# A change to a kernel

A Trainium2 kernel in raw Bass. Each change is traced through the code before it is run; then its result is given, and at the end why.

## The inputs

From the reference program:

~~~python
D_MODEL = 1024
BATCH = 1
SEQ = 1024
DEPTH = 1
D_MIX = D_MODEL
D_SSM = D_MIX // 2
SSM_GROUP = 16
N_SSM_GROUPS = D_SSM // SSM_GROUP
SSM_STATE = 64
N_DIR = 2
DT_MIN = 1e-3
DT_MAX = 1e-1
N_HEADS = 8
QK_NOPE_DIM = 64
QK_ROPE_DIM = 32
V_HEAD_DIM = 64
D_ATTN = N_HEADS * V_HEAD_DIM
Q_LORA_RANK = 256
KV_LORA_RANK = 128
ROPE_THETA = 10000.0
Q_BLOCK = 128
D_IN = D_SSM + Q_LORA_RANK + KV_LORA_RANK + QK_ROPE_DIM
N_EXPERTS = 64
TOP_K = 6
N_EXPERT_GROUPS = 8
TOPK_GROUPS = 4
D_EXPERT = 256
N_SHARED = 1
ROUTED_SCALE = 2.5
EXPERT_BLOCK = 128
DEEPNORM_ALPHA = (2 * DEPTH) ** 0.25
DEEPNORM_BETA = (8 * DEPTH) ** -0.25
LN_EPS = 1e-5
RMS_EPS = 1e-6
kernel_name = "hybrid_s5_mla_moe_deepnorm_encoder"
~~~

The reference program's inputs, by name, type and shape:

~~~text
x: float32 [1, 1024, 1024]
w_in: float32 [1, 1024, 928]
lam_re: float32 [1, 2, 32, 64]
lam_im: float32 [1, 2, 32, 64]
log_dt: float32 [1, 2, 32]
b_re: float32 [1, 2, 32, 64, 16]
b_im: float32 [1, 2, 32, 64, 16]
c_re: float32 [1, 2, 32, 16, 64]
c_im: float32 [1, 2, 32, 16, 64]
d_skip: float32 [1, 512]
w_glu: float32 [1, 512, 512]
b_glu: float32 [1, 512]
q_norm_g: float32 [1, 256]
w_uq: float32 [1, 256, 768]
kv_norm_g: float32 [1, 128]
w_ukv: float32 [1, 128, 1024]
w_o: float32 [1, 1024, 1024]
ln1_g: float32 [1, 1024]
ln1_b: float32 [1, 1024]
w_router: float32 [1, 1024, 64]
router_bias: float32 [1, 64]
we_gate: float32 [1, 64, 1024, 256]
we_up: float32 [1, 64, 1024, 256]
we_down: float32 [1, 64, 256, 1024]
ws_gate: float32 [1, 1024, 256]
ws_up: float32 [1, 1024, 256]
ws_down: float32 [1, 256, 1024]
ln2_g: float32 [1, 1024]
ln2_b: float32 [1, 1024]
~~~

## The kernel

This version passes the check below. Parts that the changes do not touch are left out, as marked.

~~~python
import math
from contextlib import ExitStack
import concourse.bass as bass
from concourse import mybir
f32 = mybir.dt.float32
i32 = mybir.dt.int32
u32 = mybir.dt.uint32
ALU = mybir.AluOpType
ACT = mybir.ActivationFunctionType
AX = mybir.AxisListType
P = 128
D = 1024
SEQ = 1024
T = 8
NC = SEQ // T
KD = D // P
D_SSM = 512
G = 32
CH = 16
# ... lines 20 to 27 left out
N_EXPERTS = 64
TOP_K = 6
EGROUPS = 8
TOP_GROUPS = 4
F = 256
KF = F // P
QD = 32
NQ = P // QD
DQUART = D // NQ
RING = 4
OVER = SEQ * TOP_K // P
# ... lines 39 to 41 left out
COLS = OVER + N_EXPERTS
# ... lines 43 to 49 left out
def makers(nc, ctx, stage, held=None, side=None):
    def sb(name, shape, dt):
        return ctx.enter_context(nc.sbuf_tensor(f"{stage}_{name}", shape, dt, side=side))
    def ps(name, shape):
        return ctx.enter_context(nc.psum_tensor(f"{stage}_{name}", shape, f32))
    def sem(name):
        held.append(nc.alloc_semaphore(name=f"{stage}_{name}"))
        return held[-1]
# ... lines 58 to 75 left out
    def __init__(self, eng, sem, base=0):
        self.eng, self.sem, self.base, self.n = eng, sem, base, 0
    def link(self, ins):
        self.n += 1
        ins.then_inc(self.sem, 1)
        self.eng.wait_ge(self.sem, self.base + self.n)
# ... lines 82 to 106 left out
def persistent(nc, ctx, k):
    sb, _, _ = makers(nc, ctx, "all")
# ... lines 109 to 123 left out
    k.part = const[:, C_PART:C_PART + 1]
# ... lines 125 to 132 left out
    k.pick_d = nc.dram_tensor("pick_d", (TOP_K * SEQ, D), f32).ap()
# ... lines 134 to 137 left out
def project(nc, k):
    DG = 2 * G
# ... lines 140 to 142 left out
    with ExitStack() as ctx:
        sb, ps, sem = makers(nc, ctx, "proj", k.held)
# ... lines 145 to 154 left out
        p_x = ps("p_x", [P, 2, KD, P])
# ... lines 156 to 161 left out
        u_done, u_read, scaled, c_turned, cT_read, own = sem("u_done"), sem("u_read"), sem("scaled"), sem("c_turned"), sem("cT_read"), sem("own")
# ... lines 163 to 173 left out
        b1 = sb("b1", [P, DG, CH], f32)
        b2 = sb("b2", [P, DG, CH], f32)
# ... lines 176 to 184 left out
        block = ctx.enter_context(nc.Block())
        @block.sync
        def _(sp):
# ... lines 188 to 216 left out
        def _(pe):
            def turn_x(t):
# ... lines 219 to 222 left out
                for half in range(2):
                    for q in range(4):
                        kk = half * 4 + q
# ... lines 226 to 277 left out
        def _(act):
# ... lines 279 to 303 left out
        def _(dve):
# ... lines 305 to 416 left out
def attention(nc, k):
    SCALE = DQ ** -0.5
    with ExitStack() as ctx:
        sb, ps, sem = makers(nc, ctx, "att", k.held)
# ... lines 421 to 427 left out
        bias = sb("bias", [P, 2], f32)
# ... lines 429 to 444 left out
        block = ctx.enter_context(nc.Block())
        @block.sync
        def _(sp):
            def load(h, u):
                sp.dma_start(wq[:, u], k.w_uq[0].rearrange("(k p) n -> p k n", p=P)[:, :, bass.ds(h * DQ, DQ)]).then_inc(w_in[u], 16)
                sp.dma_start(wkv[:, u, :], k.w_ukv[0][:, bass.ds(h * (NOPE + DV), NOPE + DV)]).then_inc(w_in[u], 16)
            load(0, 0)
            load(1, 1)
            with sp.Fori(1, HEADS // 2) as hh:
                for u in range(2):
                    h = hh * 2 + u
                    sp.wait_ge(part_done, (h - 1) * len(PARTS))
                    load(h, u)
        @block.tensor
        def _(pe):
# ... lines 460 to 466 left out
            def part(h, u, i, nth_weights=None, first=False):
# ... lines 468 to 525 left out
        def _(act):
# ... lines 527 to 538 left out
            def head(hh, u, following):
                h = hh * 2 + u
                for t in range(T):
# ... lines 542 to 548 left out
                    nc.scalar.activation(prT[:, t % 2, 4:8, :], p_t[:, 4:8, :], ACT.Copy).then_inc(pT_act, 1)
# ... lines 550 to 557 left out
        def _(dve):
# ... lines 559 to 567 left out
            def top(ch, h, t):
                dve.wait_ge(scored, h * T + (t + 1))
                ch.link(nc.vector.tensor_reduce(nmax[:, t % 2:t % 2 + 1], p_s[:, t % 2, :], AX.X, ALU.max, negate=True))
                nc.vector.tensor_scalar(bias[:, t % 2:t % 2 + 1], nmax[:, t % 2:t % 2 + 1], SCALE, None, ALU.mult).then_inc(biased, 1)
# ... lines 572 to 590 left out
            dve.sem_inc(o_read, 1)
# ... lines 592 to 600 left out
def s5_scan(nc, k):
    GB = 8
    NG = 2 * GB
    S = T + 1
    with ExitStack() as ctx:
        sb, ps, sem = makers(nc, ctx, "ssm", k.held)
# ... lines 607 to 630 left out
        p_y = ps("p_y", [P, 2, 4, NC])
# ... lines 632 to 636 left out
        block = ctx.enter_context(nc.Block())
        NBATCH = G // GB
        @block.sync
        def _(sp):
            sp.sem_inc(y_out, 1)
            uv = k.u_d.rearrange("(g c) (j n) -> j c g n", c=CH, j=T)
            for j in range(T):
                sp.dma_start(U[j * CH:(j + 1) * CH, :, :], uv[j]).then_inc(u_in, 16)
            yv = k.ys_d.rearrange("(g c) (j n) -> j c g n", c=CH, j=T)
            with sp.Fori(0, NBATCH) as b:
                sp.wait_ge(ka_done, b + 1)
                for j in range(T):
                    sp.dma_start(kt[j * CH:(j + 1) * CH, :, :],
                                 ka[:, :, T - 1 - j:2 * T - 1 - j, :].rearrange("c g l d -> c g (l d)")).then_inc(kt_in, 16)
                sp.wait_ge(y_kept, b * 2 + 2)
                for j in range(T):
                    sp.dma_start(yv[j][:, bass.ds(b * GB, GB), :], ysb[j * CH:(j + 1) * CH, :, :]).then_inc(y_out, 16)
            sp.wait_ge(y_out, 16 * T * NBATCH + 1)
        @block.tensor
        def _(pe):
# ... lines 657 to 708 left out
        def _(act):
            with act.Fori(0, NBATCH) as b:
                for x in range(4):
                    act.wait_ge(vs_turned, b * 4 + x + 1)
                    nc.scalar.activation(w_in[:, 4 * x:4 * x + 4, 0:P], p_w[:, :, :], ACT.Copy)
                    nc.scalar.activation(w_in[:, 4 * x:4 * x + 4, P:3 * N], p_w[:, :, 0:N], ACT.Copy).then_inc(win_done, 1)
                for d in range(2):
                    act.wait_ge(ph_done, b * 2 + d + 1)
                    nc.scalar.activation(fr[:, 1], fr[:, 0], ACT.Abs).then_inc(abs_done, 1)
                    nc.scalar.activation(sin_t[:, d * GB:(d + 1) * GB, :], fr[:, 0], ACT.Sin, scale=k.sgn2pi)
                    act.wait_ge(abs_done, b * 2 + d + 1)
                    nc.scalar.activation(cos_t[:, d * GB:(d + 1) * GB, :], fr[:, 1], ACT.Sin, scale=-6.2831850, bias=k.half_pi).then_inc(tab_done, 1)
                for x in range(2):
                    act.wait_ge(k_done, b * 4 + x + 1)
                    nc.scalar.activation(ka[:, x * 4:x * 4 + 4, 0:T, :], (p_k, p_w)[x][0:CH, :, :].rearrange("c g (l d) -> c g l d", d=CH),
                                         ACT.Copy).then_inc(k_kept, 1)
                act.wait_ge(y_out, b * 16 * T + 1)
                for half in range(2):
                    act.wait_ge(y_done, b * 2 + half + 1)
                    nc.scalar.activation(ysb[:, half * 4:half * 4 + 4, :], p_y[:, half], ACT.Copy).then_inc(y_kept, 1)
        @block.vector
        def _(dve):
# ... lines 731 to 762 left out
            with dve.Fori(0, NBATCH) as b:
# ... lines 764 to 769 left out
                def tables(d):
# ... lines 771 to 776 left out
                    tt(fr[:, 0], fr[:, 0], rnd, ALU.subtract).then_inc(own_p, 1)
                    dve.wait_ge(own_p, b * 2 + d + 2)
                    dve.sem_inc(ph_done, 1)
                def edges(d):
# ... lines 781 to 783 left out
                    combine(ed1[:, d * GB:(d + 1) * GB], pw[:, 0], pw[:, 1], k.e1[:, dg, :], k.c2[:, dg, :], ALU.subtract, S).then_inc(ed_done, 1)
# ... lines 785 to 787 left out
                for d in range(2):
                    dg = bass.ds(b * GB + d * G, GB)
                    pw = k.pb[:, :, dg, 1:S] if d == 0 else k.pw[:, :, dg, 0:T]
                    combine(vs[:, d * GB:(d + 1) * GB], pw[:, 0], pw[:, 1], k.b1[:, dg, :], k.b2[:, dg, :], ALU.add, T).then_inc(vs_done, 1)
# ... lines 792 to 802 left out
                dve.sem_inc(ka_done, 1)
# ... lines 804 to 806 left out
def s5_gate(nc, k):
    GELU = 2.0 * math.sqrt(2.0 / math.pi)
    with ExitStack() as ctx:
        sb, ps, sem = makers(nc, ctx, "glu", k.held)
# ... lines 811 to 820 left out
        block = ctx.enter_context(nc.Block())
        @block.sync
        def _(sp):
            for m in range(4):
                rows = slice(m * P, (m + 1) * P)
                sp.dma_start(y[:, m, :], k.ys_d[rows, :]).then_inc(yu_in[m], 16)
                sp.dma_start(u[:, m, :], k.u_d[rows, :]).then_inc(yu_in[m], 16)
            sp.dma_start(w[:, :, :], k.w_glu[0].rearrange("(k p) n -> p k n", p=P)).then_inc(w_in, 16)
            sp.dma_start(k.mix_w[:, :, :], k.w_o[0].rearrange("(k p) n -> p k n", p=P)).then_inc(k.mix_w_in, 16)
            sp.dma_start(k.ws_gu[:, :, 0:F], k.ws_gate[0].rearrange("(p k) n -> p k n", k=KD)).then_inc(k.ws_in, 16)
            sp.dma_start(k.ws_gu[:, :, F:2 * F], k.ws_up[0].rearrange("(p k) n -> p k n", k=KD)).then_inc(k.ws_in, 16)
            sp.dma_start(k.ws_dn[:, :, :], k.ws_down[0].rearrange("(k p) n -> p k n", p=P)).then_inc(k.ws_in, 16)
        @block.scalar
        def _(act):
            for m in range(4):
                rows = slice(m * P, (m + 1) * P)
                act.dma_start(skip[:, m:m + 1], k.d_skip[0, rows].rearrange("(p o) -> p o", o=1)).then_inc(skip_in, 16)
            for m in range(4):
                rows = slice(m * P, (m + 1) * P)
                act.dma_start(bg[:, m:m + 1], k.b_glu[0, rows].rearrange("(p o) -> p o", o=1)).then_inc(bg_in, 16)
            for m in range(4):
                act.wait_ge(cub, m + 1)
                nc.scalar.activation(sg[:, m, :], k.sT[:, m, :], ACT.Sigmoid, scale=GELU).then_inc(sig, 1)
            act.wait_ge(bg_in, 64)
            for m in range(4):
                act.wait_ge(z_done, 2 * m + 2)
                act.wait_ge(s_done, 4)
                nc.scalar.activation(sg[:, m, :], p_z[:, m, :], ACT.Sigmoid, bias=bg[:, m:m + 1]).then_inc(z_sig, 1)
        @block.tensor
        def _(pe):
            pe.wait_ge(w_in, 16)
            for kk in range(4):
                pe.wait_ge(s_done, kk + 1)
                for m in range(4):
                    for half in range(2):
                        last = nc.tensor.matmul(p_z[:, m, half * 512:(half + 1) * 512], w[:, kk, m * P:(m + 1) * P],
                                                k.sT[:, kk, half * 512:(half + 1) * 512], start=(kk == 0), stop=(kk == 3))
                        if kk == 3:
                            last.then_inc(z_done, 1)
        @block.vector
        def _(dve):
# ... lines 862 to 876 left out
            dve.wait_ge(z_done, 8)
# ... lines 878 to 889 stand in the diff
    one = bass.ds(expert, 1)
    eng.dma_start(gate_up[:, 0, :], k.we_gate[0].rearrange("e (p k) f -> e p (k f)", k=KD)[one].rearrange("e p w -> (e p) w")).then_inc(k.gu_in[slot], 16)
    eng.dma_start(gate_up[:, 1, :], k.we_up[0].rearrange("e (p k) f -> e p (k f)", k=KD)[one].rearrange("e p w -> (e p) w")).then_inc(k.gu_in[slot], 16)
    eng.dma_start(down[:, :], k.we_down[0].rearrange("e (p k) n -> e p (k n)", k=KF)[one].rearrange("e p w -> (e p) w")).then_inc(k.dn_in[slot], 16)
def mix_norm_route(nc, k):
    with ExitStack() as ctx:
        sb, ps, sem = makers(nc, ctx, "mix", k.held)
        w_o = k.mix_w
        w_r = sb("w_r", [P, KD, N_EXPERTS], f32)
        r_bias = sb("r_bias", [P, N_EXPERTS], f32)
        g1 = sb("g1", [P, D], f32)
        b1 = sb("b1", [P, D], f32)
# ... lines 902 to 904 left out
        mv = sb("mv", [P, 2, 2], f32)
        std = sb("std", [P, 2], f32)
        rstd = sb("rstd", [P, 1], f32)
# ... lines 908 to 921 left out
        k.x1T = sb("x1T", [P, KD, SEQ], f32)
# ... lines 923 to 932 left out
        where_i = sb("where_i", [P, 2], i32)
# ... lines 934 to 938 left out
        p_m = ps("p_m", [P, 2, D])
        p_x = ps("p_x", [P, KD, P])
        p_o = ps("p_o", [P, 512])
        p_log = ps("p_log", [P, 512])
        p_rank, p_log = p_o[:, 0:N_EXPERTS], p_log[:, 0:N_EXPERTS]
# ... lines 944 to 950 stand in the diff
        x_turned, xT_act, logits = sem("x_turned"), sem("xT_act"), sem("logits")
        score_done, member_done, ranked, rank_read, own = sem("score_done"), sem("member_done"), sem("ranked"), sem("rank_read"), sem("own")
        gu_done, sig_done, h_done = sem("gu_done"), sem("sig_done"), sem("h_done")
        block = ctx.enter_context(nc.Block())
        @block.sync
        def _(sp):
            sp.dma_start(g1[:, :], k.ln1_g.to_broadcast([P, D])).then_inc(ln_in, 16)
            sp.dma_start(b1[:, :], k.ln1_b.to_broadcast([P, D])).then_inc(ln_in, 16)
            sp.dma_start(w_r[:, :, :], k.w_router[0].rearrange("(p k) n -> p k n", k=KD)).then_inc(wr_in, 16)
# ... lines 960 to 964 left out
            for t in range(T):
                sp.wait_ge(x1_done, t + 1)
# ... lines 967 to 970 left out
            sp.dma_start(k.over_expert[0:1, :], k.expert_d[0:OVER].rearrange("(o p) -> o p", o=1)).then_inc(expert_in, 16)
            sp.wait_ge(scattered, 16 * T * TOP_K)
            sp.dma_start(entries[OVER:COLS, :, :].rearrange("b s o -> b (s o)"),
                         k.slot_d[0:N_EXPERTS * P, :].rearrange("(b s) o -> b (s o)", s=P)).then_inc(main_in, 16)
            for t in range(T):
                sp.wait_ge(x1_out[t], 16)
# ... lines 977 to 1000 stand in the diff
                                         k.slot_d.rearrange("(b s) o -> b (s o)", s=P),
                                         bass.IndirectOffsetOnAxis(ap=where_i[0:OVER, 1:2], axis=0)).then_inc(over_in, 16)
        @block.tensor
        def _(pe):
# ... lines 1005 to 1028 left out
            def turn_x(t):
                pe.wait_ge(x1_done, t + 1)
                for half in range(2):
                    for q in range(4):
                        kk = half * 4 + q
                        last = nc.tensor.transpose(p_x[:, kk, :], k.x[:, t, kk::KD], k.ident)
                    last.then_inc(x_turned, 1)
            def route(t):
# ... lines 1037 to 1041 left out
                for kk in range(KD):
                    last = nc.tensor.matmul(p_log, k.x1T[:, kk, t * P:(t + 1) * P], w_r[:, kk, :], start=(kk == 0), stop=(kk == KD - 1))
                last.then_inc(logits, 1)
            def rank(t):
                pe.wait_ge(member_done, t + 1)
# ... lines 1047 to 1051 left out
            turn_o(0)
            turn_o(1)
# ... lines 1054 to 1065 stand in the diff
                    turn_o(t + 3)
                if t + 2 < T:
# ... lines 1068 to 1083 stand in the diff
                nc.tensor.transpose(p_x[:, NQ + c, 0:COLS], entries[:, :, 1 + c], k.ident[0:COLS, 0:COLS])
            pe.wait_ge(spread_done, 1)
            for g in range(NQ):
                last = nc.tensor.transpose(p_x[:, g, 0:COLS], spread[:, g, :, :].rearrange("b q i -> b (q i)"), k.ident[0:COLS, 0:COLS])
            last.then_inc(table_turned, 1)
        @block.scalar
        def _(act):
            def keep_oT(t):
                act.wait_ge(o_turned, t + 1)
                nc.scalar.activation(oT[:, t % 2, :, :].rearrange("p k t -> p (k t)"), p_o[:, :], ACT.Copy).then_inc(oT_done, 1)
            def deviation(t):
                act.wait_ge(var_done, t + 1)
                nc.scalar.activation(std[:, t % 2:t % 2 + 1], mv[:, t % 2, 1:2], ACT.Sqrt).then_inc(std_done, 1)
            def gate(n):
                act.wait_ge(gu_done, n + 1)
                if n >= 2:
                    act.wait_ge(h_done, n - 1)
                nc.scalar.activation(sig[:, n % 2, :], p_m[:, n % 2, 0:512], ACT.Sigmoid).then_inc(sig_done, 1)
# ... lines 1102 to 1105 left out
            for t in range(T):
                act.wait_ge(x_turned, 2 * t + 2)
                nc.scalar.activation(k.x1T[:, :, t * P:(t + 1) * P], p_x[:, :, :], ACT.Copy).then_inc(xT_act, 1)
# ... lines 1109 to 1117 left out
            gate(3)
        @block.vector
# ... lines 1120 to 1125 stand in the diff
                    cols = slice(half * 512, (half + 1) * 512)
                    dve.wait_ge(mixed, 2 * t + half + 1)
                    nc.vector.scalar_tensor_tensor(r[:, cols], k.x[:, t, cols], ALPHA, p_m[:, t % 2, cols], ALU.mult, ALU.add).then_inc(mix_read, 1)
                dve.wait_ge(mix_read, 2 * t + 2)
                nc.vector.bn_stats(stats[:, 0, :], r[:, 0:512])
                ch.link(nc.vector.bn_stats(stats[:, 1, :], r[:, 512:D]))
# ... lines 1132 to 1143 stand in the diff
                ch.link(nc.vector.tensor_tensor(choice[:, :], sc, r_bias[:, :], ALU.add))
                for g in range(EGROUPS):
# ... lines 1146 to 1163 left out
                nc.vector.tensor_reduce(member[:, t % 2, :], hot[:, :, :].rearrange("p k e -> p e k"), AX.X, ALU.add).then_inc(member_done, 1)
# ... lines 1165 to 1170 left out
            def place(t):
                dve.wait_ge(ranked, t + 1)
                nc.vector.tensor_tensor(hots[:, :, :], hot[:, :, :], p_rank.unsqueeze(1).to_broadcast([P, TOP_K, N_EXPERTS]),
                                        ALU.mult).then_inc(rank_read, 1)
                dve.wait_ge(rank_read, t + 1)
                ch.link(nc.vector.tensor_reduce(rank[:, :], hots[:, :, :], AX.X, ALU.add))
                ch.link(nc.vector.tensor_scalar(level[:, :], rank[:, :], 1.0 / P, 0.5 / P - 0.5, ALU.mult, ALU.add))
                ch.link(nc.vector.tensor_scalar(level[:, :], level[:, :], ROUND, ROUND, ALU.add, ALU.subtract))
                ch.link(nc.vector.scalar_tensor_tensor(rank[:, :], level[:, :], float(P * (N_EXPERTS - 1)), rank[:, :], ALU.mult, ALU.add))
                ch.link(nc.vector.scalar_tensor_tensor(rank[:, :], k.picked[:, t, :], float(P), rank[:, :], ALU.mult, ALU.add))
                nc.vector.tensor_copy(k.dest[:, t * TOP_K:(t + 1) * TOP_K], rank[:, :]).then_inc(dest_done, 1)
            def hidden(n):
                out = k.s_hT[:, n % KF, n // KF * 512:(n // KF + 1) * 512]
                dve.wait_ge(sig_done, n + 1)
                ch.link(nc.vector.tensor_tensor(out, sig[:, n % 2, :], p_m[:, n % 2, 0:512], ALU.mult))
                nc.vector.tensor_tensor(out, out, p_m[:, n % 2, 512:D], ALU.mult).then_inc(h_done, 1)
# ... lines 1187 to 1193 left out
            dve.wait_ge(blank_done, 1)
            norm(0)
# ... lines 1196 to 1201 stand in the diff
                if t == 0:
# ... lines 1203 to 1213 stand in the diff
                ch.link(nc.vector.scalar_tensor_tensor(over[:, :], p_rank, float(P * m), over[:, :], ALU.is_gt, ALU.add))
            ch.link(nc.vector.tensor_tensor_scan(over_end[:, :], k.ones[:, 0:N_EXPERTS], over[:, :], 0.0, ALU.mult, ALU.add))
            ch.link(nc.vector.tensor_scalar(le[:, :], over_end[:, :], k.part, None, ALU.is_le))
# ... lines 1217 to 1220 left out
            ch.link(nc.vector.scalar_tensor_tensor(where[:, 2:3], where[:, 2:3], -1.0, k.part, ALU.mult, ALU.add))
# ... lines 1222 to 1225 left out
            hidden(2)
            dve.wait_ge(main_in, 16)
            dve.wait_ge(over_in, 16)
# ... lines 1229 to 1237 stand in the diff
    E = N_EXPERTS
    with ExitStack() as ctx:
        sb, ps, sem = makers(nc, ctx, "moe", k.held)
        k.moe_gu = [sb(f"gu{e}", [P, 2, KD * F], f32) for e in range(RING)]
        k.moe_dn = [sb(f"dn{e}", [P, KF * D], f32) for e in range(RING)]
        k.gu_in = [sem(f"gu_in{e}") for e in range(RING)]
        k.dn_in = [sem(f"dn_in{e}") for e in range(RING)]
        xg = sb("xg", [P, 2, NQ, DQUART], f32)
        x1_quarters = k.x1_d.rearrange("n (q w) -> (n q) w", q=NQ)
        xgT = sb("xgT", [P, 2, KD, P], f32)
        sig = sb("sig", [P, 2, F], f32)
        gs = sb("gs", [P, 2, F], f32)
# ... lines 1250 to 1258 stand in the diff
        p_s = ps("p_s", [P, 2, 512])
        xg_in = [sem(f"xg_in{u}") for u in range(2)]
        y_out = sem("y_out")
        x_turned = sem("x_turned")
        gu_done = sem("gu_done")
# ... lines 1264 to 1269 left out
        y_dve = sem("y_dve")
        y_act = sem("y_act")
        idx_done = sem("idx_done")
# ... lines 1273 to 1275 left out
        block = ctx.enter_context(nc.Block())
        @block.sync
        def _(sp):
            for e in range(RING):
                load_expert(sp, k, e, e)
            with sp.Fori(1, E // RING) as ee:
                for v in range(RING):
                    e = ee * RING + v
                    sp.wait_ge(gu_done, e - (RING - 1))
                    sp.wait_ge(y_done, e * 2 - (2 * RING - 2))
                    load_expert(sp, k, v, e)
            def load_over(j, v):
                expert = sp.value_load(k.over_expert[0:1, bass.ds(j, 1)], min_val=0, max_val=E - 1)
                sp.wait_ge(gu_done, j + (E - (RING - 1)))
                sp.wait_ge(y_done, j * 2 + (2 * E - (2 * RING - 2)))
# ... lines 1291 to 1296 left out
            with sp.Fori(1, OVER // RING) as round_, sp.If(n_over > round_ * RING):
# ... lines 1298 to 1300 left out
            sp.wait_ge(k.gu_in[0], 32 * (E // RING + 1))
            sp.wait_ge(k.dn_in[0], 16 * (E // RING + 1))
            sp.wait_ge(xg_in[0], 16 * NQ * (E // 2 + 1))
        @block.gpsimd
        def _(pool):
# ... lines 1306 to 1319 stand in the diff
                pool.wait_ge(y_dve, n + 1)
# ... lines 1321 to 1327 stand in the diff
            pool.wait_ge(wiped, 1)
# ... lines 1329 to 1358 stand in the diff
        def _(pe):
            def gate_up(n, c):
# ... lines 1361 to 1363 left out
                for kk in range(KD):
                    last = nc.tensor.matmul(p_gu[:, u, :], xgT[:, u, kk, :], k.moe_gu[v][:, :, kk * F:(kk + 1) * F],
                                            start=(kk == 0), stop=(kk == KD - 1))
                last.then_inc(gu_done, 1)
# ... lines 1368 to 1373 left out
            def down(n, c, first=False):
# ... lines 1375 to 1377 left out
                if not first:
                    pe.wait_ge(y_dve, e)
                    pe.wait_ge(y_act, e)
# ... lines 1381 to 1410 left out
            n_over = pe.value_load(k.n_over[0:1, 0:1], min_val=0, max_val=OVER)
            with pe.Fori(0, OVER // RING) as round_, pe.If(n_over > round_ * RING):
                for v in range(RING):
                    with pe.If(n_over > round_ * RING + v):
                        gate_up(round_, v + E)
                        turn_h(round_, v + E)
                        down(round_, v + E)
        @block.scalar
        def _(act):
# ... lines 1420 to 1450 stand in the diff
            def turn_x(e, u, gathered, free):
                dve.wait_ge(xg_in[u], gathered)
                if free is not None:
                    dve.wait_ge(gu_done, free)
                nc.vector.transpose(xgT[:, u].rearrange("p k (g i) -> p g k i", g=NQ),
                                    xg[:, u].rearrange("p g (j k) -> p g k j", k=KD)).then_inc(x_turned, 1)
            def hidden(e, u):
                dve.wait_ge(sig_done, e + 1)
                nc.vector.tensor_tensor(gs[:, u, :], sig[:, u, :], p_gu[:, u, 0:F], ALU.mult).then_inc(gs_done, 1)
                dve.wait_ge(gs_done, e + 1)
                nc.vector.tensor_tensor(h[:, u, :], gs[:, u, :], p_gu[:, u, F:2 * F], ALU.mult).then_inc(h_done, 1)
# ... lines 1462 to 1472 stand in the diff
                nc.vector.scalar_tensor_tensor(k.x[:, t, cols], k.x[:, t, cols], ALPHA, p_s[:, n % 2, :], ALU.mult, ALU.add).then_inc(s_read, 1)
                if n == 2 * T - 4:
                    turn_x(0, 0, LANDED, None)
            turn_x(1, 1, LANDED, None)
            hidden(0, 0)
# ... lines 1478 to 1500 stand in the diff
                    j = round_ * 4 + v
                    with dve.If(n_over > j):
# ... lines 1503 to 1509 stand in the diff
        NB = 4
        PE_K = 4
        g2 = sb("g2", [P, D], f32)
        b2 = sb("b2", [P, D], f32)
        yb = sb("yb", [P, NB, TOP_K, D], f32)
        stats = sb("stats2", [P, 2, 2, 6], f32)
        mv = sb("mv2", [P, T, 2], f32)
# ... lines 1517 to 1528 stand in the diff
            picks = k.pick_d.rearrange("(q n) d -> n q d", q=TOP_K)
            for t in range(T):
                if t >= NB:
                    sp.wait_ge(summed, t - NB + 1)
# ... lines 1533 to 1545 stand in the diff
                pe.wait_ge(y_in[t % NB], 16 * (t // NB + 1))
                if t >= 2:
                    pe.wait_ge(x_sum, t - 1)
                for half in range(2):
                    cols = slice(half * 512, (half + 1) * 512)
                    for q in range(PE_K):
                        last = nc.tensor.matmul(p_sum[:, t % 2, cols], k.ident, yb[:, t % NB, q, cols],
                                                start=(q == 0), stop=(q == PE_K - 1))
                last.then_inc(summed, 1)
# ... lines 1555 to 1563 stand in the diff
            act.dma_start(g2[:, :], k.ln2_g.to_broadcast([P, D])).then_inc(ln_in, 16)
            act.dma_start(b2[:, :], k.ln2_b.to_broadcast([P, D])).then_inc(ln_in, 16)
# ... lines 1566 to 1578 stand in the diff
            def add(t):
                xt = k.x[:, t, :]
                dve.wait_ge(y_in[t % NB], 16 * (t // NB + 1))
                for q in range(PE_K, TOP_K):
                    ch.link(nc.vector.tensor_tensor(xt, xt, yb[:, t % NB, q, :], ALU.add))
                dve.wait_ge(summed, t + 1)
                nc.vector.tensor_tensor(xt, xt, p_sum[:, t % 2, :], ALU.add).then_inc(x_sum, 1)
                dve.wait_ge(x_sum, t + 1)
                nc.vector.bn_stats(stats[:, t % 2, 0, :], k.x[:, t, 0:512])
# ... lines 1588 to 1611 stand in the diff
        persistent(nc, ctx, k)
        shared = ctx.enter_context(ExitStack())
        with ExitStack() as mixers:
            with ExitStack() as states:
                sb, _, _ = makers(nc, states, "states", side="right")
                k.b1, k.b2, k.c1, k.c2, k.e1, k.f2 = [sb(n, [P, 2 * G, CH], f32) for n in ("b1", "b2", "c1", "c2", "e1", "f2")]
# ... lines 1618 to 1621 left out
                with ExitStack() as latents:
                    sb, _, _ = makers(nc, latents, "latents", side="right")
# ... lines 1624 to 1627 left out
                    mixer_tile, _, _ = makers(nc, mixers, "mixers")
                    k.o = mixer_tile("o", [P, T, 512], f32)
                    attention(nc, k)
# ... lines 1631 to 1638 stand in the diff
            k.ws_in = sem("ws_in")
            with ExitStack() as mix_weights:
                sb, _, sem = makers(nc, mix_weights, "mix", k.late, side="right")
                k.mix_w = sb("w_o", [P, KD, D], f32)
                k.ws_gu = sb("gu", [P, KD, 2 * F], f32)
# ... lines 1644 to 1670 left out
~~~

## The check

Each version is built for the chip and then run in the instruction-level simulator with its race detector on. The run must end, and the outputs must be finite and agree with the reference within bounds. A version can fail by a data race, a semaphore race, a deadlock, NaN or inf, wrong values, a read of memory that it has not written, or a refusal by the build. The simulator fills memory that was never written with NaN and refuses most reads of bytes that still belong to an earlier tile.

## Change 1, to the kernel above

~~~diff
--- before.py
+++ after.py
@@ -878,12 +878,11 @@
             for m in range(4):
                 dve.wait_ge(z_sig, m + 1)
                 ch.link(nc.vector.tensor_tensor(k.sT[:, m, :], k.sT[:, m, :], sg[:, m, :], ALU.mult))
-def shared_gate_up(nc, k, n, sums):
+def shared_gate_up(nc, k, n, part, sums):
     half, f = n // KF, n % KF
-    for part in range(2):
-        for kk in range(KD):
-            last = nc.tensor.matmul(sums[:, part * 512:(part + 1) * 512], k.ws_gu[:, kk, part * F + f * P:part * F + (f + 1) * P],
-                                    k.x1T[:, kk, half * 512:(half + 1) * 512], start=(kk == 0), stop=(kk == KD - 1))
+    for kk in range(KD):
+        last = nc.tensor.matmul(sums[:, part * 512:(part + 1) * 512], k.ws_gu[:, kk, part * F + f * P:part * F + (f + 1) * P],
+                                k.x1T[:, kk, half * 512:(half + 1) * 512], start=(kk == 0), stop=(kk == KD - 1))
     return last
 def load_expert(eng, k, slot, expert):
     gate_up, down = k.moe_gu[slot], k.moe_dn[slot]
@@ -944,7 +943,7 @@
         wr_in, ln_in = sem("wr_in"), sem("ln_in")
         blank_done, blank_d, dest_done, scattered = sem("blank_done"), sem("blank_d"), sem("dest_done"), sem("scattered")
         where_done, expert_d, expert_in, over_in = sem("where_done"), sem("expert_d"), sem("expert_in"), sem("over_in")
-        main_in, spread_done, table_turned, scaled = sem("main_in"), sem("spread_done"), sem("table_turned"), sem("scaled")
+        main_in, spread_done, table_turned = sem("main_in"), sem("spread_done"), sem("table_turned")
         x1_out = [sem(f"x1_out{t}") for t in range(T)]
         o_turned, oT_done, mixed, mix_read = sem("o_turned"), sem("oT_done"), sem("mixed"), sem("mix_read")
         var_done, std_done, x1_done = sem("var_done"), sem("std_done"), sem("x1_done")
@@ -977,24 +976,15 @@
             sp.wait_ge(expert_in, 16)
         @block.gpsimd
         def _(pool):
-            def shift(t):
-                pool.wait_ge(scaled, t + 1)
-                nc.gpsimd.tensor_tensor(k.x[:, t, :], r[:, :], b1[:, :], ALU.add).then_inc(x1_done, 1)
             def scatter(t):
                 pool.wait_ge(dest_done, t + 1)
                 for q in range(TOP_K):
                     n = t * TOP_K + q
                     nc.gpsimd.indirect_dma_start(k.slot_d[:, :], bass.IndirectOffsetOnAxis(ap=k.dest[:, n:n + 1], axis=0),
                                                  k.entry[:, t, q, :], None).then_inc(scattered, 16)
-            pool.wait_ge(ln_in, 32)
             pool.wait_ge(blank_d, 16 * (BLOCKS // P))
-            shift(0)
             for t in range(T):
-                if t + 1 < T:
-                    shift(t + 1)
-                if t:
-                    scatter(t - 1)
-            scatter(T - 1)
+                scatter(t)
             pool.wait_ge(where_done, 1)
             pool.wait_ge(scattered, 16 * T * TOP_K)
             nc.gpsimd.indirect_dma_start(entries[0:OVER, :, :].rearrange("b s o -> b (s o)"), None,
@@ -1054,12 +1044,14 @@
             mix(0)
             turn_o(2)
             mix(1)
-            def shared(n):
+            def shared(n, part):
                 if n == 0:
                     pe.wait_ge(k.ws_in, 48)
                 if n >= 2:
                     pe.wait_ge(h_done, n - 1)
-                shared_gate_up(nc, k, n, p_m[:, n % 2, :]).then_inc(gu_done, 1)
+                last = shared_gate_up(nc, k, n, part, p_m[:, n % 2, :])
+                if part:
+                    last.then_inc(gu_done, 1)
             for t in range(T):
                 turn_x(t)
                 if t + 3 < T:
@@ -1068,16 +1060,19 @@
                     mix(t + 2)
                 else:
                     pe.wait_ge(mix_read, 2 * t + 2)
-                    shared(t + 2 - T)
+                    shared(t + 2 - T, 0)
                 if t:
                     rank(t - 1)
                 route(t)
-            shared(2)
+                if t + 2 >= T:
+                    shared(t + 2 - T, 1)
             pe.wait_ge(rank_read, T - 1)
             rank(T - 1)
             pe.wait_ge(rank_read, T)
             nc.tensor.matmul(p_rank, k.ones, seen[:, T % 2, :], start=True, stop=True).then_inc(ranked, 1)
-            shared(3)
+            for n in range(2, 4):
+                for part in range(2):
+                    shared(n, part)
             pe.wait_ge(main_in, 16)
             pe.wait_ge(over_in, 16)
             for c in range(2):
@@ -1120,6 +1115,7 @@
         def _(dve):
             ch = Chain(dve, own)
             def norm(t):
+                xt = k.x[:, t, :]
                 if t:
                     dve.wait_ge(x1_done, t)
                 for half in range(2):
@@ -1132,12 +1128,12 @@
                 ch.link(nc.vector.bn_aggr(mv[:, t % 2, :], stats[:, :, :].rearrange("p a b -> p (a b)")))
                 ch.link(nc.vector.tensor_scalar(mv[:, t % 2, 1:2], mv[:, t % 2, 1:2], LN_EPS, None, ALU.add))
                 nc.vector.tensor_copy(rstd[:, :], mv[:, t % 2, 1:2]).then_inc(var_done, 1)
+                if t == 0:
+                    dve.wait_ge(ln_in, 32)
+                ch.link(nc.vector.scalar_tensor_tensor(r[:, :], r[:, :], mv[:, t % 2, 0:1], g1[:, :], ALU.subtract, ALU.mult))
                 dve.wait_ge(std_done, t + 1)
                 ch.link(nc.vector.reciprocal(rstd[:, :], std[:, t % 2:t % 2 + 1]))
-                ch.link(nc.vector.tensor_scalar(r[:, :], r[:, :], mv[:, t % 2, 0:1], rstd[:, 0:1], ALU.subtract, ALU.mult))
-                if t == 0:
-                    dve.wait_ge(ln_in, 32)
-                nc.vector.tensor_tensor(r[:, :], r[:, :], g1[:, :], ALU.mult).then_inc(scaled, 1)
+                nc.vector.scalar_tensor_tensor(xt, r[:, :], rstd[:, 0:1], b1[:, :], ALU.mult, ALU.add).then_inc(x1_done, 1)
             def route(t):
                 sc = score[:, t % 2, :]
                 dve.wait_ge(score_done, t + 1)
@@ -1196,6 +1192,8 @@
             for t in range(T):
                 if t + 1 < T:
                     norm(t + 1)
+                if t == T - 1:
+                    hidden(0)
                 if t:
                     place(t - 1)
                 route(t)
@@ -1203,11 +1201,8 @@
                     ch.link(nc.vector.tensor_copy(seen[:, 1, :], member[:, 0, :]))
                 else:
                     ch.link(nc.vector.tensor_tensor(seen[:, (t + 1) % 2, :], seen[:, t % 2, :], member[:, t % 2, :], ALU.add))
-                if t == T - 1:
-                    dve.sem_inc(member_done, 1)
-                    hidden(0)
+            place(T - 1)
             hidden(1)
-            place(T - 1)
             dve.wait_ge(ranked, T + 1)
             ch.link(nc.vector.tensor_scalar(over[:, :], p_rank, float(P), None, ALU.is_gt))
             for m in range(2, LEVELS):
@@ -1229,9 +1224,9 @@
             nc.vector.tensor_copy(spread[:, :, :, :], entries[:, :, 0].rearrange("b (g i) -> b g i", g=NQ)
                                   .unsqueeze(2).to_broadcast([COLS, NQ, NQ, QD])).then_inc(spread_done, 1)
             dve.wait_ge(table_turned, 1)
-            ch.link(nc.vector.tensor_scalar(k.block_tok[:, :, :].rearrange("p b g -> p g b"), p_x[:, 0:NQ, 0:COLS],
+            ch.link(nc.vector.tensor_scalar(k.block_idx[:, :, 0:NQ].rearrange("p b g -> p g b"), p_x[:, 0:NQ, 0:COLS],
                                             float(NQ), k.quad, ALU.mult, ALU.add))
-            ch.link(nc.vector.tensor_copy(k.block_dst[:, :], p_x[:, NQ, 0:COLS]))
+            ch.link(nc.vector.tensor_copy(k.block_idx[:, :, NQ], p_x[:, NQ, 0:COLS]))
             ch.link(nc.vector.tensor_copy(k.block_w[:, :], p_x[:, NQ + 1, 0:COLS]))
             hidden(3)
 def moe_experts(nc, k):
@@ -1250,9 +1245,7 @@
         h = sb("h", [P, 2, F], f32)
         hT = sb("hT", [P, 2, KF, P], f32)
         y = sb("y", [P, 2, D], f32)
-        idx = sb("idx", [P, 2, NQ], i32)
-        dst = sb("dst", [P, 4, 1], i32)
-        wgt = sb("wgt", [P, 4, 1], f32)
+        idx = sb("idx", [P, 6, NQ + 1], i32)
         p_gu = ps("p_gu", [P, 2, 2 * F])
         p_h = ps("p_h", [P, 512])
         p_y = ps("p_y", [P, D])
@@ -1306,14 +1299,12 @@
             def gather(n, col, u, c, free=None):
                 if free is not None:
                     pool.wait_ge(x_turned, free)
-                nc.gpsimd.tensor_copy(dst[:, c, :], k.block_dst[:, bass.ds(col, 1)]).then_inc(idx_done, 1)
-                nc.gpsimd.tensor_copy(wgt[:, c, :], k.block_w[:, bass.ds(col, 1)]).then_inc(idx_done, 1)
-                nc.gpsimd.tensor_copy(idx[:, u, :], k.block_tok[:, bass.ds(col, 1), :].rearrange("p b g -> p (b g)")).then_inc(idx_done, 1)
-                pool.wait_ge(idx_done, n * 3 + 3)
+                nc.gpsimd.tensor_copy(idx[:, c, :], k.block_idx[:, bass.ds(col, 1), :].rearrange("p b g -> p (b g)")).then_inc(idx_done, 1)
+                pool.wait_ge(idx_done, n + 1)
                 pool.sem_inc(idx_seen, 1)
                 for g in range(NQ):
                     nc.gpsimd.indirect_dma_start(xg[:, u, g, :], None, x1_quarters,
-                                                 bass.IndirectOffsetOnAxis(ap=idx[:, u, g:g + 1], axis=0),
+                                                 bass.IndirectOffsetOnAxis(ap=idx[:, c, g:g + 1], axis=0),
                                                  bounds_check=NQ * SEQ - 1, oob_is_err=False).then_inc(xg_in[u], 16)
             def scatter(n, u, c, first=False):
                 pool.wait_ge(y_act, n + 1)
@@ -1321,7 +1312,7 @@
                 if not first:
                     pool.wait_ge(y_out, n * 16)
                 pool.sem_inc(y_taken, 1)
-                nc.gpsimd.indirect_dma_start(k.pick_d[:, :], bass.IndirectOffsetOnAxis(ap=dst[:, c, :], axis=0),
+                nc.gpsimd.indirect_dma_start(k.pick_d[:, :], bass.IndirectOffsetOnAxis(ap=idx[:, c, NQ:NQ + 1], axis=0),
                                              y[:, u, :], None, bounds_check=TOP_K * SEQ - 1,
                                              oob_is_err=False).then_inc(y_out, 16)
             nc.gpsimd.memset(xg[:, :, :, :], 0.0).then_inc(wiped, 1)
@@ -1329,30 +1320,30 @@
             gather(0, OVER, 0, 0)
             gather(1, OVER + 1, 1, 1)
             gather(2, OVER + 2, 0, 2, free=1)
+            gather(3, OVER + 3, 1, 3, free=2)
             scatter(0, 0, 0, first=True)
-            gather(3, OVER + 3, 1, 3, free=2)
-            scatter(1, 1, 1)
-            with pool.Fori(0, E // 4 - 1) as ee:
-                for v in range(4):
-                    e = ee * 4 + v
-                    gather(e + 4, ee * 4 + (OVER + 4 + v), v % 2, v, free=e + 3)
-                    scatter(e + 2, v % 2, (v + 2) % 4)
-            gather(E, 0, 0, 0, free=E - 1)
+            with pool.Fori(0, (E - 4) // 6) as ee:
+                for v in range(6):
+                    e = ee * 6 + v
+                    gather(e + 4, ee * 6 + (OVER + 4 + v), v % 2, (v + 4) % 6, free=e + 3)
+                    scatter(e + 1, (v + 1) % 2, (v + 1) % 6)
+            gather(E, 0, 0, 4, free=E - 1)
+            scatter(E - 3, 1, 1)
             scatter(E - 2, 0, 2)
             scatter(E - 1, 1, 3)
             n_over = pool.value_load(k.n_over[0:1, 0:1], min_val=0, max_val=OVER)
             with pool.If(n_over > 0):
-                scatter(E, 0, 0)
+                scatter(E, 0, 4)
             for j in range(1, 4):
                 with pool.If(n_over > j):
-                    gather(E + j, j, j % 2, j, free=E + j - 1)
-                    scatter(E + j, j % 2, j)
+                    gather(E + j, j, j % 2, 4 + j % 2, free=E + j - 1)
+                    scatter(E + j, j % 2, 4 + j % 2)
             with pool.Fori(1, OVER // 4) as round_, pool.If(n_over > round_ * 4):
                 for v in range(4):
                     j = round_ * 4 + v
                     with pool.If(n_over > j):
-                        gather(j + E, j, v % 2, v, free=j + (E - 1))
-                        scatter(j + E, v % 2, v)
+                        gather(j + E, j, v % 2, 4 + v % 2, free=j + (E - 1))
+                        scatter(j + E, v % 2, 4 + v % 2)
             pool.wait_ge(y_out, n_over * 16 + 16 * E)
             pool.sem_inc(all_out, 1)
         @block.tensor
@@ -1420,31 +1411,31 @@
             def gate(e, u):
                 act.wait_ge(gu_done, e + 1)
                 nc.scalar.activation(sig[:, u, :], p_gu[:, u, 0:F], ACT.Sigmoid).then_inc(sig_done, 1)
-            def keep_y(e, u, c, sent=True):
+            def keep_y(e, u, col, sent=True):
                 act.wait_ge(y_done, e * 2 + 1)
                 if sent:
                     act.wait_ge(y_out, e * 16 - 16)
-                nc.scalar.activation(y[:, u, 0:512], p_y[:, 0:512], ACT.Copy, scale=wgt[:, c, :]).then_inc(y_act, 1)
+                nc.scalar.activation(y[:, u, 0:512], p_y[:, 0:512], ACT.Copy, scale=k.block_w[:, bass.ds(col, 1)]).then_inc(y_act, 1)
             gate(0, 0)
             gate(1, 1)
-            keep_y(0, 0, 0, sent=False)
+            keep_y(0, 0, OVER, sent=False)
             gate(2, 0)
-            keep_y(1, 1, 1, sent=False)
+            keep_y(1, 1, OVER + 1, sent=False)
             with act.Fori(0, E // 4 - 1) as ii:
                 for v in range(4):
                     i = ii * 4 + v + 2
                     gate(i + 1, (v + 1) % 2)
-                    keep_y(i, v % 2, (v + 2) % 4)
+                    keep_y(i, v % 2, ii * 4 + (OVER + 2 + v))
             gate(E - 1, 1)
-            keep_y(E - 2, 0, 2)
-            keep_y(E - 1, 1, 3)
+            keep_y(E - 2, 0, OVER + E - 2)
+            keep_y(E - 1, 1, OVER + E - 1)
             n_over = act.value_load(k.n_over[0:1, 0:1], min_val=0, max_val=OVER)
             with act.Fori(0, OVER // 4) as round_, act.If(n_over > round_ * 4):
                 for v in range(4):
                     j = round_ * 4 + v
                     with act.If(n_over > j):
                         gate(j + E, v % 2)
-                        keep_y(j + E, v % 2, v)
+                        keep_y(j + E, v % 2, j)
         @block.vector
         def _(dve):
             LANDED = 16 * NQ
@@ -1462,11 +1453,11 @@
             def keep_hT(e, u):
                 dve.wait_ge(h_turned, e + 1)
                 nc.vector.tensor_copy(hT[:, u, :, :].rearrange("p k t -> p (k t)"), p_h[:, 0:KF * P]).then_inc(hT_done, 1)
-            def keep_y(e, u, c, sent=True):
+            def keep_y(e, u, col, sent=True):
                 dve.wait_ge(y_done, e * 2 + 2)
                 if sent:
                     dve.wait_ge(y_out, e * 16 - 16)
-                nc.vector.tensor_scalar(y[:, u, 512:D], p_y[:, 512:D], wgt[:, c, :], None, ALU.mult).then_inc(y_dve, 1)
+                nc.vector.tensor_scalar(y[:, u, 512:D], p_y[:, 512:D], k.block_w[:, bass.ds(col, 1)], None, ALU.mult).then_inc(y_dve, 1)
             for n in range(2 * T):
                 t, cols = n // 2, slice(n % 2 * 512, (n % 2 + 1) * 512)
                 dve.wait_ge(s_done, n + 1)
@@ -1478,23 +1469,23 @@
             keep_hT(0, 0)
             turn_x(2, 0, 2 * LANDED, 1)
             hidden(1, 1)
-            keep_y(0, 0, 0, sent=False)
+            keep_y(0, 0, OVER, sent=False)
             keep_hT(1, 1)
             turn_x(3, 1, 2 * LANDED, 2)
             hidden(2, 0)
-            keep_y(1, 1, 1, sent=False)
+            keep_y(1, 1, OVER + 1, sent=False)
             keep_hT(2, 0)
             with dve.Fori(0, E // 4 - 1) as ii:
                 for v in range(4):
                     i, u = ii * 4 + v + 2, v % 2
                     turn_x(i + 2, u, ii * (2 * LANDED) + (v // 2 + 3) * LANDED, i + 1)
                     hidden(i + 1, 1 - u)
-                    keep_y(i, u, (v + 2) % 4)
+                    keep_y(i, u, ii * 4 + (OVER + 2 + v))
                     keep_hT(i + 1, 1 - u)
             hidden(E - 1, 1)
-            keep_y(E - 2, 0, 2)
+            keep_y(E - 2, 0, OVER + E - 2)
             keep_hT(E - 1, 1)
-            keep_y(E - 1, 1, 3)
+            keep_y(E - 1, 1, OVER + E - 1)
             n_over = dve.value_load(k.n_over[0:1, 0:1], min_val=0, max_val=OVER)
             with dve.Fori(0, OVER // 4) as round_, dve.If(n_over > round_ * 4):
                 for v in range(4):
@@ -1503,7 +1494,7 @@
                         turn_x(j + E, v % 2, round_ * (2 * LANDED) + (E // 2 + v // 2 + 1) * LANDED, j + (E - 1))
                         hidden(j + E, v % 2)
                         keep_hT(j + E, v % 2)
-                        keep_y(j + E, v % 2, v)
+                        keep_y(j + E, v % 2, j)
 def combine(nc, k):
     with ExitStack() as ctx:
         sb, ps, sem = makers(nc, ctx, "comb", k.held)
@@ -1517,12 +1508,11 @@
         var = sb("var2", [P, T], f32)
         std = sb("std2", [P, T], f32)
         rstd = sb("rstd2", [P, T], f32)
-        nbias = sb("nbias2", [P, T], f32)
         p_sum = ps("p_sum", [P, 2, D])
         ln_in, own, var_done, std_done = sem("ln2_in"), sem("c_own"), sem("var_done2"), sem("std_done2")
         y_in = [sem(f"y_in{b}") for b in range(NB)]
-        added, summed, x_sum = sem("added"), sem("summed"), sem("x_sum")
-        shift_done, normed, scaled, out_done, out_sent = sem("shift_done"), sem("normed"), sem("scaled2"), sem("out_done"), sem("out_sent")
+        summed, x_sum = sem("summed"), sem("x_sum")
+        out_done, out_sent = sem("out_done"), sem("out_sent")
         block = ctx.enter_context(nc.Block())
         @block.sync
         def _(sp):
@@ -1533,13 +1523,6 @@
                     sp.wait_ge(x_sum, t - NB + 1)
                 sp.dma_start(yb[:, t % NB, :, :], picks[t * P:(t + 1) * P]).then_inc(y_in[t % NB], 16)
             sp.wait_ge(out_sent, 16 * T)
-        @block.gpsimd
-        def _(pool):
-            out = k.out[0].rearrange("(c j) d -> j c d", j=T)
-            pool.wait_ge(ln_in, 32)
-            for t in range(T):
-                pool.wait_ge(scaled, t + 1)
-                nc.gpsimd.tensor_tensor(k.x[:, t, :], k.x[:, t, :], b2[:, :], ALU.add).then_inc(out_done, 1)
         @block.tensor
         def _(pe):
             for t in range(T):
@@ -1555,9 +1538,6 @@
         @block.scalar
         def _(act):
             out = k.out[0].rearrange("(c j) d -> j c d", j=T)
-            def normalize(t):
-                act.wait_ge(shift_done, t + 1)
-                nc.scalar.activation(k.x[:, t, :], k.x[:, t, :], ACT.Identity, bias=nbias[:, t:t + 1], scale=rstd[:, t:t + 1]).then_inc(normed, 1)
             def send(t):
                 act.wait_ge(out_done, t + 1)
                 act.dma_start(out[t], k.x[:, t, :]).then_inc(out_sent, 16)
@@ -1566,13 +1546,10 @@
             for t in range(T):
                 act.wait_ge(var_done, t + 1)
                 nc.scalar.activation(std[:, t:t + 1], var[:, t:t + 1], ACT.Sqrt).then_inc(std_done, 1)
-                if t >= 1:
-                    normalize(t - 1)
-                if t >= 3:
-                    send(t - 3)
-            normalize(T - 1)
-            for t in range(T - 3, T):
-                send(t)
+                if t >= 2:
+                    send(t - 2)
+            send(T - 2)
+            send(T - 1)
         @block.vector
         def _(dve):
             ch = Chain(dve, own)
@@ -1588,24 +1565,14 @@
                 ch.link(nc.vector.bn_stats(stats[:, t % 2, 1, :], k.x[:, t, 512:D]))
                 ch.link(nc.vector.bn_aggr(mv[:, t, :], stats[:, t % 2, :, :].rearrange("p a b -> p (a b)")))
                 nc.vector.tensor_scalar(var[:, t:t + 1], mv[:, t, 1:2], LN_EPS, None, ALU.add).then_inc(var_done, 1)
-            def shift(t):
+                if t == 0:
+                    dve.wait_ge(ln_in, 32)
+                ch.link(nc.vector.scalar_tensor_tensor(xt, xt, mv[:, t, 0:1], g2[:, :], ALU.subtract, ALU.mult))
                 dve.wait_ge(std_done, t + 1)
                 ch.link(nc.vector.reciprocal(rstd[:, t:t + 1], std[:, t:t + 1]))
-                nc.vector.scalar_tensor_tensor(nbias[:, t:t + 1], mv[:, t, 0:1], -1.0, rstd[:, t:t + 1], ALU.mult, ALU.mult).then_inc(shift_done, 1)
-            def scale(t):
-                dve.wait_ge(normed, t + 1)
-                nc.vector.tensor_tensor(k.x[:, t, :], k.x[:, t, :], g2[:, :], ALU.mult).then_inc(scaled, 1)
+                nc.vector.scalar_tensor_tensor(xt, xt, rstd[:, t:t + 1], b2[:, :], ALU.mult, ALU.add).then_inc(out_done, 1)
             for t in range(T):
                 add(t)
-                if t >= 1:
-                    shift(t - 1)
-                if t == 2:
-                    dve.wait_ge(ln_in, 32)
-                if t >= 2:
-                    scale(t - 2)
-            shift(T - 1)
-            scale(T - 2)
-            scale(T - 1)
 def build(nc, k):
     with ExitStack() as ctx:
         k.held, k.late = [], []
@@ -1631,8 +1598,7 @@
                 s5_scan(nc, k)
             k.sT = mixer_tile("sT", [P, 4, SEQ], f32)
             sb, _, sem = makers(nc, shared, "shared", k.late, side="right")
-            k.block_tok = sb("block_tok", [P, COLS, NQ], i32)
-            k.block_dst = sb("block_dst", [P, COLS], i32)
+            k.block_idx = sb("block_idx", [P, COLS, NQ + 1], i32)
             k.block_w = sb("block_w", [P, COLS], f32)
             k.ws_dn = sb("dn", [P, KF, D], f32)
             k.s_hT = sb("hT", [P, KF, SEQ], f32)
~~~

### Trace

1. Hunks in order.
- `shared_gate_up` takes one `part`.
- `scaled` is dropped. Pool `shift` is removed and Pool's loop over t only scatters.
- PE `shared(n, part)` is split around `rank`/`route`; `shared(2)` moves to the end, before `shared(3)`. Banks of `p_m`, semaphore `gu_done`.
- DVE `norm` does the whole normalisation: `r`, `mv`, `rstd`, `k.x`, `x1_done`.
- `hidden(0)` moves before `place(6)`, `place(T - 1)` before `hidden(1)`, and the extra `member_done` increment goes.
- `block_tok` and `block_dst` become `block_idx`.
- MoE: `idx` has six slots, `dst`/`wgt` go, `idx_done` rises once per gather, the Pool loop is six wide, and `keep_y` reads `block_w` directly.
- `combine`: the Pool block and `normalize`/`shift`/`scale` go; DVE does two fused operations; `send` lags by two.

2. PE tail of the mix stage. t=6: `turn_x(6)`, wait `mix_read` 14 (both halves of norm(6) have read `p_m[:, 0]`), `shared(0,0)`, `rank(5)`, `route(6)`, `shared(0,1)`, gu_done=1. t=7: wait 16, `shared(1,0)` in `p_m[:, 1]`, `rank(6)`, `route(7)`, `shared(1,1)`, gu_done=2. Parts 0 and 1 write different banks, and gates read only after the part-1 increment, so bank ownership holds. n=0,1 read x1T columns 0..511, finished by t=3; n=2,3 come after `route(7)`.

3. Can `hidden(0)`, now before `place(6)`, block DVE for ever? It needs sig_done 1, so gu_done 1, so PE `route(6)` after `rank(5)` (member_done 6, from DVE t=5). If ACT puts gate(0) after the scores of t=7, that needs PE `route(7)` after `rank(6)`: member_done 7 comes from route(6) at DVE t=6, and x1_done 8 from norm(7), also t=6. Neither needs `place(6)`. The body of ACT's loop and of `rank` is left out; the printed lines show no cycle.

4. After the loop: `place(7)` needs ranked 8. PE waits rank_read 7 (`place(6)`, done at t=7), then runs `rank(7)`. `hidden(1)` follows with sig_done 2. PE `shared(2, .)` waits h_done 1 and overwrites `p_m[:, 0]`; `shared(3, .)` waits h_done 2. gate(2) has gu_done 3 and h_done 1. DVE waits ranked 9, issued by PE before `shared(2)`. No wait points backwards.

5. The removed `dve.sem_inc(member_done, 1)`: does the last matmul still see `seen[:, T % 2]`? That write is linked before `place(T-1)`, whose first operation raises rank_read to 8; PE waits `rank_read, T`. Ordered. Printed member_done waits go only to t+1=8, so nothing printed needs 9.

6. `norm`. `r` is written with mix_read waited to 2t+2; the statistics are linked. The fused operation reads `r`, `mv[0:1]`, `g1` after `ln_in` 32, which also covers `b1`. `tensor_copy(rstd)` is not linked, but std_done t+1 follows ACT's wait on var_done t+1, so `reciprocal` comes later. The last operation writes `xt` and raises x1_done. norm(t+1) begins with `wait_ge(x1_done, t)` in its own numbering, which protects `r` and `rstd`. k.x[t] was last read under mix_read. (r-mean)*g*rstd+b is the same value. All operands start at partition 0, so the two SBUF inputs of each operation share a quadrant.

7. Table. `block_idx[:, :, 0:NQ]` as p g b has shape 4 x 112, matching `p_x[:, 0:NQ, 0:COLS]`; column NQ is copied from `p_x[:, NQ]`. Both are written by linked DVE operations before the MoE block. Bytes: 112*5*4=2240, equal to 1792+448.

8. MoE loop: (64-4)/6=10 trips, e=0..59. Gathers 4..63, slots (v+4)%6=(e+4)%6; scatters 1..60, slots (v+1)%6. The prologue gathers 0..3 and scatters 0. The tail gathers 64 in slot 4, then scatters 61, 62, 63 from slots 1, 2, 3: 61%6=1, 62%6=2, 63%6=3. Parity u is kept, since 6 is even.

9. Is an index slot overwritten while a DMA reads it? e=2: gather(6) writes slot 0. Before it, scatter(2) waited y_out 32, so scatter(0) has landed. gather(0) landed too: x_turned 5 follows the `xg_in` waits. Generally gather(e+4) replaces e-2, and scatter(e) waited e*16, covering e-2. Gather(64) replaces 58; scatter(60) waited 960, covering 59. Overflow: j=1 uses slot 5 (held 59). j=2 writes slot 4; scatter(65) waited 65*16, covering 64. j=3 and j=4 alternate the same way. The landing of each is waited, so SWDGE's lack of order between DMAs does no harm.

10. Pool cores: `idx_done` n+1 is waited after the copy, gather 64 gives 65, and the conditional gathers increase monotonically. The count matches one increment per gather.

11. Later scatters: can keep_y starve? keep_y(e) needs y_out 16(e-1), meaning scatters 0..e-2. Pool's gather(e+4) needs turn_x(e+2), which DVE issues after keep_y(e-1), needing scatters up to e-3; Pool has issued scatter(e) by then. First case: gather(3) before scatter(0) needs x_turned 2, from turn_x(1), which needs no scatter. Last: gather(64) needs turn_x(62), after keep_y(59), needing scatter 57; 60 is already issued. No cycle.

12. Weights. Expert e uses OVER+e: i=ii*4+v+2 gives ii*4+OVER+2+v; overflow j uses column j, matching the gather column. `block_w` was written in the mix block and nobody rewrites it. The new form is a [P,1] pointer scalar with a loop-dependent `bass.ds(col, 1)` on ACT (scale) and DVE. The Trainium skill, "ScalarE activation tables", says a pointer operand's field is its SBUF address; it does not say whether that address may come from a register. f32 and [P,1] are legal for both engines. This remains the open point for the builder.

13. `combine`. bn_aggr is linked, so the in-place fused write to `xt` follows the statistics reads. `ln_in` 32 is waited at t=0. ACT supplies std_done t+1 from var_done t+1, raised before DVE's wait. ACT's send(t-2) needs out_done t-1, which DVE raises before add(t) finishes. Sends cover 0..5, then 6 and 7: 128 on `out_sent`. `yb` reuse still waits `summed` and `x_sum`.

14. No race, cycle or wrong index follows from the printed lines. The riskiest memory access is the reuse of an `idx` slot, closed by `pool.wait_ge(y_out, n * 16)` in the previous scatter together with the x_turned wait. The remaining doubt is whether the build accepts a register-offset pointer scalar, and ACT's hidden gate placement. The forecast is a pass.

Verdict before the run: it passes the check (chance of passing: 77 in 100).

### Result

The version passed the check. It also gave the right result on a Trainium2 chip.

## Why change 1 passed

A near version failed with a data race:

~~~text
RaceCondition: Single-core race (core 0)
WRITE(mix_r) without proper synchronization with prior op READ(mix_r) which is DVE instruction #825, but this WRITE is only synchronized with DVE instructions through #824.
[cut]
~~~

From that version to this one:

~~~diff
--- before.py
+++ after.py
@@ -1117,4 +1117,6 @@
             def norm(t):
                 xt = k.x[:, t, :]
+                if t:
+                    dve.wait_ge(x1_done, t)
                 for half in range(2):
                     cols = slice(half * 512, (half + 1) * 512)
@@ -1244,5 +1246,5 @@
         hT = sb("hT", [P, 2, KF, P], f32)
         y = sb("y", [P, 2, D], f32)
-        idx = sb("idx", [P, 4, NQ + 1], i32)
+        idx = sb("idx", [P, 6, NQ + 1], i32)
         p_gu = ps("p_gu", [P, 2, 2 * F])
         p_h = ps("p_h", [P, 512])
@@ -1321,10 +1323,10 @@
             gather(3, OVER + 3, 1, 3, free=2)
             scatter(0, 0, 0, first=True)
-            with pool.Fori(0, E // 4 - 1) as ee:
-                for v in range(4):
-                    e = ee * 4 + v
-                    gather(e + 4, ee * 4 + (OVER + 4 + v), v % 2, v, free=e + 3)
-                    scatter(e + 1, (v + 1) % 2, (v + 1) % 4)
-            gather(E, 0, 0, 0, free=E - 1)
+            with pool.Fori(0, (E - 4) // 6) as ee:
+                for v in range(6):
+                    e = ee * 6 + v
+                    gather(e + 4, ee * 6 + (OVER + 4 + v), v % 2, (v + 4) % 6, free=e + 3)
+                    scatter(e + 1, (v + 1) % 2, (v + 1) % 6)
+            gather(E, 0, 0, 4, free=E - 1)
             scatter(E - 3, 1, 1)
             scatter(E - 2, 0, 2)
@@ -1332,15 +1334,15 @@
             n_over = pool.value_load(k.n_over[0:1, 0:1], min_val=0, max_val=OVER)
             with pool.If(n_over > 0):
-                scatter(E, 0, 0)
+                scatter(E, 0, 4)
             for j in range(1, 4):
                 with pool.If(n_over > j):
-                    gather(E + j, j, j % 2, j, free=E + j - 1)
-                    scatter(E + j, j % 2, j)
+                    gather(E + j, j, j % 2, 4 + j % 2, free=E + j - 1)
+                    scatter(E + j, j % 2, 4 + j % 2)
             with pool.Fori(1, OVER // 4) as round_, pool.If(n_over > round_ * 4):
                 for v in range(4):
                     j = round_ * 4 + v
                     with pool.If(n_over > j):
-                        gather(j + E, j, v % 2, v, free=j + (E - 1))
-                        scatter(j + E, v % 2, v)
+                        gather(j + E, j, v % 2, 4 + v % 2, free=j + (E - 1))
+                        scatter(j + E, v % 2, 4 + v % 2)
             pool.wait_ge(y_out, n_over * 16 + 16 * E)
             pool.sem_inc(all_out, 1)
~~~

The most exposed place is `r`, a single buffer reused for every tile. The change moves its last read from the Pool `shift` to the closing `scalar_tensor_tensor(xt, r[:, :], rstd[:, 0:1], b1[:, :], ...)` on DVE, which raises `x1_done` but is not chained. `norm(t + 1)` on the same queue then rewrites `r`. At the head of each later `norm`, `if t:` / `dve.wait_ge(x1_done, t)` waits until closing operations 0 to t-1 have completed, so norm(1) waits for 1 and norm(7) for 7.

The near version lacks those two lines. It also has four `idx` slots where this version has six, but the printed message does not concern `idx`. Its message names a write of `mix_r` against a prior read of `mix_r`, DVE instruction #825, with ordering only through #824. The pair is likely the first write of `r` in the next `norm` against the unchained closing read, with #824 likely the linked `reciprocal`.

The deciding rule comes from the message: program order on DVE does not count as ordering a later write after an earlier read. The Vector skill page measures only the read-after-write case, so the chip's behaviour without the wait is not shown (not run). The same wait stands in the kernel before the change, where the last reader of `r` was Pool's `shift`, which also raised `x1_done`.

The trace in hindsight. The forecast was right. Step 6 decided it: it named the x1_done wait as what protects `r` and `rstd`. Recounts agree: 10 trips, gather 64 in slot 4 after 58, scatter(60) waiting for 960, 2240 table bytes, 128 on `out_sent`. Step 14 called the `idx` slot reuse riskiest; that reuse is sound, but the message shows `r` to be just as exposed. The result settles step 12's doubt: the register-offset `k.block_w` pointer scalar builds and gives right values in the simulator and on the chip. Step 3, and the gate placement in step 14, rested on left-out lines; the pass shows no hang there.

To carry over. When a change moves a buffer's last read onto the compute engine that next rewrites it, check that a wait that covers this read, or an explicit drain, stands before the rewrite; the checker does not accept queue order for it.
